# A change to a kernel

A Trainium2 kernel in Tile. Each change is traced through the code before it is run; then its result is given, and at the end why.

## The inputs

From the reference program:

~~~python
D_MODEL = 1024
BATCH = 1
SEQ = 512
DEPTH = 1
D_MIX = D_MODEL
ATT_HEADS = 8
ATT_KV_HEADS = 2
ATT_HEAD_DIM = 64
WINDOW = 128
ATT_BLOCK = 128
GLA_HEADS = 4
GLA_DK = 64
GLA_DV = 128
GLA_GATE_RANK = 16
GLA_TAU = 16.0
GLA_CHUNK = 64
PEER_HEADS = 8
PEER_QDIM = 256
N_KEYS = 128
N_EXPERTS = N_KEYS * N_KEYS
PEER_TOPK = 16
PEER_BLOCK = 128
NORM_EPS = 1e-6
ATT_Q_W = ATT_HEADS * ATT_HEAD_DIM
ATT_KV_W = ATT_KV_HEADS * ATT_HEAD_DIM
GLA_QK_W = GLA_HEADS * GLA_DK
GLA_V_W = GLA_HEADS * GLA_DV
IN_SIZES = (ATT_Q_W, ATT_KV_W, ATT_KV_W, GLA_QK_W, GLA_QK_W, GLA_V_W, GLA_V_W, GLA_GATE_RANK)
IN_WIDTH = sum(IN_SIZES)
CHUNK = 64
Q_BLOCK = 128
EPS = 1e-6
D_FF = 2816
N_MOD = 9
MLA_HEADS = 8
MLA_Q_RANK = 768
MLA_KV_RANK = 256
MLA_NOPE = 128
MLA_ROPE = 64
MLA_V = 128
ROPE_THETA = 10000.0
GDN_HEADS = 8
GDN_DK = 128
GDN_DV = 128
CONV_W = 4
N_BRANCH = 2
D_IN = sum(IN_SPLITS)
_drawn_inputs = setup_inputs
def setup_inputs(seed=0):
    out = dict(first_inputs(seed))
    for name, value in second_inputs(seed + 1).items():
        if name != "x":
            out[name + "_2"] = value
    return out
def setup_inputs(seed=0):
    import zlib
    import numpy as np
    out = dict(_drawn_inputs(seed))
    spreads = {}
    factors = {'b_ada': 3.802,
     'norm1_w': 8.0,
     'attn_sinks': 64.0,
     'gla_gate_bias': 8.0,
     'gla_norm_w': 8.0,
     'norm2_w': 8.0,
     'peer_wq': 3.906,
     'peer_subkeys': 3.896,
     'peer_u': 4.333,
     'peer_v': 3.869,
     'final_norm_w': 2.813,
     'b_ada_2': 7.28,
     'g_ffn1_2': 7.25,
     'g_mix_2': 6.02,
     'g_q_lat_2': 8.0,
     'w_uq_2': 3.418,
     'g_kv_lat_2': 8.0,
     'g_gdn_out_2': 8.0,
     'g_ffn2_2': 7.564}
    for name, (base, spread) in spreads.items():
        noise = np.random.default_rng([zlib.crc32(name.encode()), seed]).standard_normal(out[name].shape)
        drawn = base * np.exp(spread * noise) if base else spread * noise
        out[name] = __import__('jax').numpy.asarray(drawn.astype(out[name].dtype))
    for name, factor in factors.items():
        out[name] = (out[name] * factor).astype(out[name].dtype)
    return out
~~~

## The kernel

This version passes the check below. Parts that the changes do not touch are left out, as marked.

~~~python
import math
from contextlib import ExitStack
from itertools import chain
import numpy as np
import concourse.bass as bass
import concourse.tile as tile
from concourse import mybir
F32 = mybir.dt.float32
F32R = mybir.dt.float32r
F16 = mybir.dt.float16
U32 = mybir.dt.uint32
I32 = mybir.dt.int32
AF = mybir.ActivationFunctionType
OP = mybir.AluOpType
AX = mybir.AxisListType
S = 512
D = 1024
NT = 4
TD = 384
NTG = TD // 32
NF = 64
EPS = 1e-6
NEG = -1e30
GLA_LEVELS = (32, 16, 8, 4, 2, 1)
GDN_LEVELS = (2, 4, 8, 16)
HALVES = (slice(0, 256), slice(256, 512))
VEC = {}
_o = 0
for _n, _w in (("b_ada", 48), ("norm1", 8), ("norm2", 8), ("final", 8), ("b_ada2", 72), ("g_ffn1", 8),
               ("g_mix", 8), ("g_q", 6), ("g_kv", 2), ("g_ffn2", 8), ("g_final", 8), ("gla_norm", 1),
               ("gla_bias", 2), ("g_gdn", 1), ("conv", 96), ("dt_bias", 1), ("a_log", 1), ("sinks", 8)):
    VEC[_n] = (_o, _w)
    _o += _w
NVEC = _o
def _consts():
    p = np.arange(128)[:, None]
    f = np.arange(128)[None, :]
    c = {}
    c["ident"] = (p == f).astype(np.float32)
    prev = np.where(f > p, 0.0, NEG)
    cur = np.where(f <= p, 0.0, NEG)
    c["attmask"] = np.concatenate([prev, cur], 1).astype(np.float32)
    t = np.arange(S)[None, :] * np.ones((128, 1))
    c["reset"] = (t % 64 != 0).astype(np.float32)
    i = np.arange(64)[None, :]
    c["caus64"] = np.where(p % 64 <= i, 0.0, NEG).astype(np.float32)
    i = np.arange(32)[None, :]
    c["m1T"] = -((p % 32 // 2 == i // 2) & (p % 2 == 0) & (i % 2 == 1)).astype(np.float32)
    c["i32"] = (p % 32 == i).astype(np.float32)
    for s in GDN_LEVELS:
        c[f"w{s}"] = ((p % 32 // (2 * s) == i // (2 * s)) & (p % (2 * s) >= s) & (i % (2 * s) < s)).astype(np.float32)
    c["swap"] = (f == np.where(p % 64 < 32, p + 32, p - 32)).astype(np.float32)
    inv = np.float32(10000.0) ** (-np.arange(0, 64, 2, dtype=np.float32) / np.float32(64))
    ang = np.arange(S, dtype=np.float32)[:, None] * inv[None, :].astype(np.float32)
    cos, sin = np.cos(ang).T, np.sin(ang).T
    c["cos"] = np.concatenate([cos] * 4, 0).astype(np.float32)
    c["sin"] = np.concatenate([-sin, sin] * 2, 0).astype(np.float32)
    c["thr"] = np.broadcast_to(np.array([0, 16, 24, 32, 40, 44, 48, 52] + list(range(56, 64))), (128, 16)).astype(np.float32)
    c["iota"] = np.broadcast_to(f, (128, 128)).astype(np.float32)
    gm = [((p // (2 * L) == f // (2 * L)) & (p % (2 * L) < L) & (f % (2 * L) >= L)) for L in GLA_LEVELS]
    gm.append(p == f)
    return c, np.concatenate(gm, 1).astype(np.uint32)
CST, GMASK = _consts()
COFF = {}
_o = 0
for _n, _a in CST.items():
    COFF[_n] = (_o, _a.shape[1])
    _o += _a.shape[1]
NCST = _o
class Kern:
    def __init__(self, tc, ctx, I, out):
        self.tc, self.nc, self.ctx, self.I, self.out = tc, tc.nc, ctx, I, out
        E = ctx.enter_context
        self.weng = self.wr = self.ps = None
        self.cp = E(tc.tile_pool(name="cp", bufs=1))
        self.wp = E(tc.tile_pool(name="wp", bufs=1))
        self.dp = E(tc.tile_pool(name="dp", bufs=1, space=bass.MemoryType.DRAM))
        cp = self.cp
        self.xT = cp.tile([128, 8, S], F32, name="xT")
        self.hhi = cp.tile([128, 8, S], F32R, name="hhi")
        self.hlo = cp.tile([128, 8, S], F32R, name="hlo")
        self.vec = cp.tile([128, NVEC], F32, name="vec")
        self.ident = cp.tile([128, 128], F32, name="ident")
        self.ones = cp.tile([128, 2], F32, name="ones")
        self.mod1 = cp.tile([128, 48], F32, name="mod1")
        self.mod2 = cp.tile([128, 72], F32, name="mod2")
        self.modc = cp.tile([128, 64], F32, name="modc")
    def pool(self, name, bufs):
        return self.tc.tile_pool(name=name, bufs=bufs, reuse_waits="tile")
    def banks(self, **n):
        assert sum(n.values()) <= 8
        if self.ps is not None:
            self.ps_open.close()
        self.ps_open = self.ctx.enter_context(ExitStack())
        p = self.ps_open.enter_context(self.tc.tile_pool(name="ps", bufs=1, space=bass.MemoryType.PSUM,
                                                         reuse_waits="tile"))
        self.ps = (p, n)
    def bank(self, tag):
        p, n = self.ps
        return p.tile([128, 512], F32, name="ps_" + tag, tag=tag, bufs=n[tag])
    def v(self, name, i=None):
        o, w = VEC[name]
        return self.vec[:, o:o + w] if i is None else self.vec[:, o + i:o + i + 1]
    def cload(self, pool, name):
        o, w = COFF[name]
        t = pool.tile([128, w], F32, name="c_" + name)
        self.nc.sync.dma_start(t, self.I["cst"][:, o:o + w])
        return t
    def split(self, hi, lo, src, eng=None):
        self.nc.scalar.copy(hi, src)
        if eng is self.nc.gpsimd:
            eng.tensor_sub(lo, src, hi.bitcast(F32))
        else:
            self.nc.vector.tensor_sub(lo, src, hi.bitcast(F32))
    def ring(self, bufs):
        if self.wr is not None:
            self.wr_open.close()
        self.wr_open = self.ctx.enter_context(ExitStack())
        self.wr = self.wr_open.enter_context(self.tc.tile_pool(name="wr", bufs=bufs, side="right", reuse_waits="tile"))
    def wload(self, src, cols=1024):
        nc = self.nc
        raw = self.wp.tile([128, 1024], F32, name="wraw", bufs=3)
        nc.sync.dma_start(raw[:, :cols], src)
        hi = self.wr.tile([128, 1024], F32R, name="whi")
        lo = self.wr.tile([128, 1024], F32R, name="wlo")
        self.split(hi[:, :cols], lo[:, :cols], raw[:, :cols], self.weng)
        return hi, lo
    def mm3(self, ps, w, c0, xhi, xlo, start, stop):
        nc = self.nc
        hi, lo = w[0][:, c0:c0 + 128], w[1][:, c0:c0 + 128]
        nc.tensor.matmul(ps, hi, xhi, start=start, stop=False)
        nc.tensor.matmul(ps, hi, xlo, start=False, stop=False)
        nc.tensor.matmul(ps, lo, xhi, start=False, stop=stop)
    def proj(self, src, hi, lo, kt=8, tag="mm", w=None):
        w = w or self.wload(src.rearrange("p k m -> p (k m)"), kt * 128)
        ps = self.bank(tag)
        n = hi.shape[2]
        for k in range(kt):
            self.mm3(ps[:, :n], w, k * 128, hi[:, k, :], lo[:, k, :], k == 0, k == kt - 1)
        return ps
    def proj_group(self, srcs, tags, hi, lo, kt=8):
        self.weng = self.nc.gpsimd
        ws = [self.wload(s.rearrange("p k m -> p (k m)"), kt * 128) for s in srcs]
        self.weng = None
        ps = [self.bank(t) for t in tags]
        for k in range(kt):
            for w, o in zip(ws, ps):
                self.mm3(o, w, k * 128, hi[:, k, :], lo[:, k, :], k == 0, k == kt - 1)
        return ps
    def rsqrt(self, pool, out, x, n, tag="rs"):
        nc = self.nc
        y = pool.tile([128, 32], F32, name=tag + "_y", bufs=2)
        u = pool.tile([128, 32], F32, name=tag + "_u", bufs=2)
        a = pool.tile([128, 32], F32, name=tag + "_a", bufs=2)
        y, u, a = y[:, :n], u[:, :n], a[:, :n]
        nc.vector.tensor_scalar(y.bitcast(I32), x.bitcast(I32), -0.5, 1597463007.0, op0=OP.mult, op1=OP.add)
        nc.vector.tensor_scalar(u, x, -0.5, None, op0=OP.mult)
        for i in range(3):
            nc.vector.tensor_mul(a, u, y)
            nc.vector.tensor_mul(a, a, y)
            nc.vector.scalar_tensor_tensor(out if i == 2 else y, a, 1.5, y, op0=OP.add, op1=OP.mult)
    def colsum(self, pst, c0, sq, n_step=1):
        for n in range(NT):
            c = c0 + n * n_step
            self.nc.tensor.matmul(pst[:, c:c + 1], sq[:, n * 128:(n + 1) * 128], self.ones[:, :1],
                                  start=True, stop=True)
    def rowbc(self, ps, cols):
        for n in range(NT):
            self.nc.tensor.transpose(ps[:, n * 128:(n + 1) * 128], cols[:, n:n + 1].to_broadcast([128, 128]),
                                     self.ident)
    def rstd_row(self, pool, tiles, dim, eps=EPS):
        nc = self.nc
        acc = None
        for i, x in enumerate(tiles):
            sq = pool.tile([128, S], F32, name="n_sq", bufs=3)
            nc.scalar.activation(sq, x, AF.Square)
            if acc is None:
                acc = pool.tile([128, S], F32, name="n_acc", bufs=1)
                first = sq
            elif i == 1:
                nc.vector.tensor_add(acc, first, sq)
            else:
                nc.vector.tensor_add(acc, acc, sq)
        pst = self.bank("c")
        self.colsum(pst, 0, acc)
        ss = pool.tile([128, 4], F32, name="n_ss", bufs=2)
        nc.vector.tensor_scalar(ss, pst[:, :4], 1.0 / dim, eps, op0=OP.mult, op1=OP.add)
        r = pool.tile([128, 4], F32, name="n_r", bufs=2)
        self.rsqrt(pool, r, ss, 4)
        ps = self.bank("c")
        self.rowbc(ps, r)
        return ps
    def norm_mod(self, x, hi, lo, A, B):
        nc, n = self.nc, x.shape[1]
        with self.pool("nm", 2) as p:
            R = self.rstd_row(p, [x[:, k, :] for k in range(n)], 128 * n)
            for k in range(n):
                self.mod_tile(p, x[:, k, :], hi[:, k, :], lo[:, k, :], A[:, k:k + 1],
                              None if B is None else B[:, k:k + 1], R)
    def mod_tile(self, p, x, hi, lo, a, b, R):
        nc = self.nc
        t = p.tile([128, S], F32, name="n_t", bufs=2)
        nc.vector.scalar_tensor_tensor(t, x, a, R, op0=OP.mult, op1=OP.mult)
        if b is None:
            self.split(hi, lo, t)
        else:
            nc.scalar.activation(hi, t, AF.Identity, bias=b)
            nc.vector.scalar_tensor_tensor(lo, t, b, hi.bitcast(F32), op0=OP.add, op1=OP.subtract)
    def half_norm(self):
        self.hn_open = self.ctx.enter_context(ExitStack())
        self.hn = self.hn_open.enter_context(self.tc.tile_pool(name="hn", bufs=1, side="right", reuse_waits="tile"))
        return self.hn.tile([128, S], F32, name="h_acc", bufs=1)
    def half_add(self, acc, m, sl=slice(0, S)):
        nc = self.nc
        if m == 0:
            nc.scalar.activation(acc[:, sl], self.xT[:, m, sl], AF.Square)
            return
        sq = self.hn.tile([128, S], F32, name="h_sq", bufs=2)[:, sl]
        nc.scalar.activation(sq, self.xT[:, m, sl], AF.Square)
        nc.vector.tensor_add(acc[:, sl], acc[:, sl], sq)
    def half_stat(self, acc, sl):
        nc = self.nc
        pst = self.bank("c")
        for n in range(2):
            nc.tensor.matmul(pst[:, n:n + 1], acc[:, sl][:, n * 128:(n + 1) * 128], self.ones[:, :1],
                             start=True, stop=True)
        ss = self.hn.tile([128, 2], F32, name="h_ss", bufs=2)
        nc.vector.tensor_scalar(ss, pst[:, :2], 1.0 / D, EPS, op0=OP.mult, op1=OP.add)
        r = self.hn.tile([128, 2], F32, name="h_r", bufs=2)
        self.rsqrt(self.hn, r, ss, 2, "h")
        return r
    def half_row(self, r):
        R = self.bank("c")
        for n in range(2):
            self.nc.tensor.transpose(R[:, n * 128:(n + 1) * 128], r[:, n:n + 1].to_broadcast([128, 128]), self.ident)
        return R[:, :256]
    def tail(self, ws, tags, hi, lo, gate, acc, srcs=()):
        ps = [self.bank(t) for t in tags]
        kt = len(hi)
        self.weng = self.nc.gpsimd
        self.next_w = [self.wload(s.rearrange("p k m -> p (k m)")) for s in srcs]
        self.weng = None
        for z, sl in enumerate(HALVES):
            for m, w, o in zip(range(8 - len(ws), 8), ws, ps):
                for k in range(kt):
                    self.mm3(o[:, sl], w, k * 128, hi[k][:, sl], lo[k][:, sl], k == 0, k == kt - 1)
                x = self.xT[:, m, sl]
                self.nc.vector.scalar_tensor_tensor(x, o[:, sl], gate[:, m:m + 1], x, op0=OP.mult, op1=OP.add)
                self.half_add(acc, m, sl)
            if z == 0:
                r = self.half_stat(acc, sl)
        return acc, r
    def after_tail(self, state, tags, A, B):
        nc = self.nc
        acc, r = state
        ps = [self.bank(t) for t in tags]
        for z, sl in enumerate(HALVES):
            R = self.half_row(r)
            for k in range(8):
                t = self.hn.tile([128, 256], F32, name="h_t", bufs=2)
                hi, lo, b = self.hhi[:, k, sl], self.hlo[:, k, sl], B[:, k:k + 1]
                nc.vector.scalar_tensor_tensor(t, self.xT[:, k, sl], A[:, k:k + 1], R, op0=OP.mult, op1=OP.mult)
                nc.scalar.activation(hi, t, AF.Identity, bias=b)
                nc.vector.scalar_tensor_tensor(lo, t, b, hi.bitcast(F32), op0=OP.add, op1=OP.subtract)
                for w, o in zip(self.next_w, ps):
                    self.mm3(o[:, sl], w, k * 128, hi, lo, k == 0, k == 7)
                if z == 0 and k == 1:
                    r = self.half_stat(acc, HALVES[1])
        self.hn_open.close()
        return ps
    def ada_setup(self, pool, name):
        nc = self.nc
        c = pool.tile([128, D], F32, name="cb", bufs=1)
        src = self.I[name]
        nc.sync.dma_start(c, bass.AP(tensor=src.tensor, offset=src.offset, ap=[[0, 128], [1, D]]))
        nc.scalar.activation(c, c, AF.Silu)
        return c
    def ada_tile(self, pool, cs, src, bias, dst, m, eng=None, ring=None):
        nc = self.nc
        raw = (self.wp.tile([128, 1024], F32, name="wraw", bufs=3) if ring is None else
               ring.tile([128, 1024], F32, name="araw", bufs=2))
        nc.sync.dma_start(raw, src[m])
        d = dst[:, m:m + 1]
        if eng is nc.gpsimd:
            prod = raw if ring is not None else pool.tile([128, D], F32, name="ada_prod", bufs=1)
            eng.tensor_mul(prod, raw, cs)
        else:
            nc.vector.scalar_tensor_tensor(raw, raw, 1.0, cs, op0=OP.mult, op1=OP.mult, accum_out=d)
        def rest():
            if eng is nc.gpsimd:
                ins = nc.scalar.activation(prod, prod, AF.Copy, accum_out=d)
                if ring is not None:
                    self.tc.keep_in_program_order(ins)
            nc.gpsimd.tensor_add(d, d, bias[:, m:m + 1])
        return rest
    def ada_steps(self, pool, cs, src, bias, dst, tiles, on_dve=1, ring=None):
        rest = None
        if isinstance(cs, str):
            cs = self.ada_setup(pool, cs)
        for i, m in enumerate(tiles):
            eng = self.nc.vector if i % on_dve == on_dve - 1 else self.nc.gpsimd
            new = self.ada_tile(pool, cs, src, bias, dst, m, eng, ring)
            if rest:
                rest()
            rest = new
            yield
        if rest:
            rest()
    def amul(self, o, w, scale, n=8):
        r = self.modc[:, o:o + n]
        self.nc.vector.scalar_tensor_tensor(r, scale, 1.0, w, op0=OP.add, op1=OP.mult)
        return r
    def resid(self, m, ps, gate):
        self.nc.vector.scalar_tensor_tensor(self.xT[:, m, :], ps, gate, self.xT[:, m, :], op0=OP.mult, op1=OP.add)
    def run(self):
        nc, tc, I = self.nc, self.tc, self.I
        nc.vector.memset(self.ones, 1.0)
        with self.pool("ada1", 1) as pa:
            for k in range(0, 8, 2):
                nc.sync.dma_start(self.xT[:, k:k + 2, :], I["x"][:, k:k + 2, :])
                if k == 4:
                    cs = self.ada_setup(pa, "c")
            nc.sync.dma_start(self.vec, I["vec"])
            o, w = COFF["ident"]
            nc.sync.dma_start(self.ident, I["cst"][:, o:o + w])
            self.side = self.ada_steps(pa, cs, I["w_ada"], self.v("b_ada"), self.mod1, range(16, 40), 1)
            state = self.mix1(pa, cs)
            for _ in self.side:
                pass
        self.peer(state)
        self.second()
    def mix1(self, pa, cs):
        nc, tc, I = self.nc, self.tc, self.I
        with self.pool("m1", 1) as p:
            A = [p.tile([128, 4, S], F32R, name=n) for n in ("mAhi", "mAlo")]
            kT = p.tile([128, 2, S], F32, name="g_kT")
            qT = p.tile([128, 2, S], F32, name="g_qT")
            vt = p.tile([128, 4, NT, 128], F32, name="g_vt")
            b = p.tile([128, 2, S], F32, name="g_b")
            self.ring(4)
            self.banks(mm=2, a=2, b=2, c=1, o=1)
            with self.pool("m1f", 1) as q:
                ps = self.first_tiles(q, pa, cs)
            with self.pool("m1a", 1) as q:
                fill = self.gla_inputs(q, kT, qT, vt, b)
                self.attention(q, *A, ps, fill)
            with self.pool("m1g", 1) as q:
                G = [q.tile([128, 4, S], F32R, name=n) for n in ("mGhi", "mGlo")]
                self.banks(mm=2, a=2, b=2, c=2)
                begun = []
                src = [I["w_out"][m][:, 4:8].rearrange("p k m -> p (k m)") for m in range(8)]
                def begin():
                    for m in range(2):
                        w, o = self.wload(src[m], 512), self.bank("mm")
                        for k in range(2):
                            self.mm3(o, w, k * 128, G[0][:, k, :], G[1][:, k, :], k == 0, False)
                        begun.append((w, o))
                with self.pool("m1h", 1) as r:
                    gate = [r.tile([128, S], F32, name=f"g_gate{h}") for h in range(4)]
# ... lines 360 to 381 left out
    def mix1_fill(self, gate, hi, lo):
        nc, I = self.nc, self.I
        for h in range(4):
            pg = self.proj(I["w_in"][15 + h], self.hhi, self.hlo)
            nc.scalar.activation(gate[h], pg, AF.Tanh, scale=0.5)
            nc.vector.scalar_tensor_tensor(gate[h], gate[h], 1.0, pg, op0=OP.add, op1=OP.mult)
            yield
            for m in (2 * h, 2 * h + 1):
                self.resid(m, self.proj(I["w_out"][m][:, 0:4], hi, lo, kt=4), self.mod1[:, 16 + m:17 + m])
                next(self.side, None)
                yield
    def gla_inputs(self, q, kT, qT, vt, b):
        nc, I = self.nc, self.I
        reset = self.cload(q, "reset")
        gup = q.tile([16, 256], F32, name="gup")
        nc.sync.dma_start(gup, I["gate_up"])
        gl = q.tile([16, S], F32, name="glr")
        nc.scalar.copy(gl, self.proj(I["w_in"][6], self.hhi, self.hlo)[:16])
        z = q.tile([128, 2, S], F32, name="g_z")
        e = q.tile([128, 2, S], F32, name="g_e")
# ... lines 402 to 412 left out
        for i in range(2):
            nc.scalar.copy(kT[:, i, :], self.proj(I["w_in"][7 + i], self.hhi, self.hlo))
            yield
            nc.scalar.mul(qT[:, i, :], self.proj(I["w_in"][9 + i], self.hhi, self.hlo), 0.125)
            yield
        for h in range(4):
            gv = q.tile([128, S], F32, name="g_gv", bufs=1)
            nc.scalar.copy(gv, self.proj(I["w_in"][11 + h], self.hhi, self.hlo))
            pv = self.bank("c")
            for n in range(NT):
# ... lines 423 to 425 left out
    def first_tiles(self, p, pa, cs):
        nc, I = self.nc, self.I
        R = self.rstd_row(p, [self.xT[:, k, :] for k in range(8)], D)
        ps = [self.bank(t) for t in ("mm", "a", "b") for _ in range(2)]
        A = self.modc[:, 0:8]
        for k in range(8):
            rest = [self.ada_tile(pa, cs, I["w_ada"], self.v("b_ada"), self.mod1, m, eng)
                    for m, eng in ((k, nc.gpsimd), (8 + k, nc.vector))]
            raw = p.tile([128, 768], F32, name="f_raw", bufs=2)
            nc.sync.dma_start(raw, I["w_in_k"][k])
            whi = p.tile([128, 768], F32R, name="f_whi", bufs=2)
            wlo = p.tile([128, 768], F32R, name="f_wlo", bufs=2)
            nc.scalar.copy(whi, raw)
            nc.vector.tensor_sub(wlo, raw, whi.bitcast(F32))
            for r in rest:
                r()
            a, b = A[:, k:k + 1], self.mod1[:, k:k + 1]
            nc.vector.scalar_tensor_tensor(a, self.mod1[:, 8 + k:9 + k], 1.0, self.v("norm1", k),
                                           op0=OP.add, op1=OP.mult)
            self.mod_tile(p, self.xT[:, k, :], self.hhi[:, k, :], self.hlo[:, k, :], a, b, R)
            for m in range(6):
                self.mm3(ps[m], (whi, wlo), m * 128, self.hhi[:, k, :], self.hlo[:, k, :], k == 0, k == 7)
        return ps
    def attention(self, q, mhi, mlo, ps, fill):
        nc, I = self.nc, self.I
        mask = self.cload(q, "attmask")
        akT = q.tile([128, S], F32, name="akT")
        avT = q.tile([128, S], F32, name="avT")
        aqT = q.tile([128, 4, S], F32, name="aqT")
# ... lines 455 to 458 left out
        vt = q.tile([128, NT, 128], F32, name="vt")
# ... lines 460 to 464 left out
        for n in range(NT):
# ... lines 466 to 469 left out
            P = q.tile([128, 8, 256], F32, name="attP", bufs=2)
            mx = q.tile([128, 8], F32, name="att_mx", bufs=2)
# ... lines 472 to 484 left out
            ng = q.tile([128, 8], F32, name="att_ng", bufs=2)
            nc.vector.tensor_scalar(ng, mx, -1.0, None, op0=OP.mult)
            es = q.tile([128, 8], F32, name="att_es", bufs=2)
            nc.vector.tensor_add(es, self.v("sinks"), ng)
            nc.scalar.activation(es, es, AF.Exp)
            sm = q.tile([128, 8], F32, name="att_sm", bufs=2)
# ... lines 491 to 494 left out
            rc = q.tile([128, 8], F32, name="att_rc", bufs=2)
# ... lines 496 to 502 left out
            for g in range(2):
                gs = slice(g * 64, g * 64 + 64)
                for kb in range(nb):
# ... lines 506 to 509 left out
                    PT = q.tile([128, 512], F32, name="attPT", bufs=3)
# ... lines 511 to 515 left out
    def gla(self, q, kT, qT, vt, b, gate, mhi, mlo, fill, begin):
        nc, I = self.nc, self.I
        T = 1.0 / 16.0
        gmask = q.tile([128, 7, 128], U32, name="gmask")
        nc.sync.dma_start(gmask.rearrange("p a b -> p (a b)"), I["gmask"])
        gn = q.tile([128, 1], F32, name="g_gn")
        nc.vector.tensor_scalar(gn, self.v("gla_norm"), 0.5, None, op0=OP.mult)
        eb = q.tile([128, 2, S], F32, name="g_eb")
        qE = q.tile([128, 2, S], F32, name="g_qE")
        att = {}
        for i in range(2):
            nc.scalar.activation(eb[:, i, :], b[:, i, :], AF.Exp, scale=T)
            nc.vector.tensor_mul(qE[:, i, :], qT[:, i, :], eb[:, i, :])
            d = q.tile([128, S], F32, name="g_d", bufs=2)
# ... lines 530 to 536 left out
            kt = q.tile([128, NT, 128], F32, name="g_kt", bufs=1)
# ... lines 538 to 546 left out
            St = q.tile([128, 8, 128], F32, name="g_S", bufs=1)
            for c in range(1, 8):
                n, e = divmod(c - 1, 2)
                U = pU[e][:, n * 128:(n + 1) * 128]
# ... lines 551 to 556 left out
            for hh in range(2):
                att[i, hh] = q.tile([128, NT, 128], F32, name=f"g_att{i}{hh}")
                nc.gpsimd.memset(att[i, hh], 0.0)
            for li in range(7):
                if li < 6:
                    L = GLA_LEVELS[li]
                    d = q.tile([128, S], F32, name="g_d", bufs=2)
# ... lines 564 to 570 left out
                    kl = ql = q.tile([128, S], F32, name="g_kl", bufs=3)
# ... lines 572 to 589 left out
            go = q.tile([128, 2, S], F32, name="g_go", bufs=2)
# ... lines 591 to 610 left out
            for hh in range(2):
                sq = q.tile([128, S], F32, name="g_d", bufs=2)
                nc.scalar.activation(sq, go[:, hh, :], AF.Square)
                self.colsum(pst, 4 * hh, sq)
            ss = q.tile([128, 8], F32, name="g_ss")
            nc.vector.tensor_scalar(ss, pst[:, :8], 1.0 / 128, EPS, op0=OP.mult, op1=OP.add)
            r = q.tile([128, 8], F32, name="g_r")
            self.rsqrt(q, r, ss, 8)
            for hh in range(2):
                h = 2 * i + hh
                R = self.bank("b")
# ... lines 622 to 625 left out
    def peer(self, state):
        nc, tc, I = self.nc, self.tc, self.I
        self.act_d = self.dp.tile([NF // 4, 128, 4 * TD], F32, name="act_d")
        self.G_d = self.dp.tile([NTG, 128, 128 * 32], F32, name="G_d")
        with ExitStack() as st:
            gp = st.enter_context(self.pool("pga", 1))
            self.idx = [gp.tile([128, 128], I32, name=f"gidx{i}") for i in range(2)]
            self.gate0 = gp.tile([128, 128], F32, name="gate0")
            self.htok = gp.tile([128, D], F32, name="htok")
            self.gacc = gp.tile([128, D], F32, name="gacc")
            ga = self.gather_steps(gp)
            self.banks(mm=2, a=2, b=2, c=2)
            with self.pool("pe", 1) as p:
                A = self.amul(8, self.v("norm2"), self.mod1[:, 32:40])
                first = self.after_tail(state, ("mm", "mm", "b"), A, self.mod1[:, 24:32])
                self.ring(4)
                tabs = [p.tile([128, TD, 2], F16, name=f"tab{i}") for i in range(4)]
# ... lines 643 to 653 left out
    def hidden(self, i2, out):
        ps = self.proj(self.I["peer_u"][i2], self.hhi[:, :, 128:], self.hlo[:, :, 128:])
        self.nc.scalar.activation(out, ps[:, :TD], AF.Gelu)
    def peer_u(self, p):
        for g in range(NF // 4):
            a = p.tile([128, 4, TD], F32, name="act", bufs=2)
            for j in range(4):
                self.hidden(4 * g + j, a[:, j, :])
                if j == 3:
                    self.nc.scalar.dma_start(self.act_d[g], a.rearrange("p a b -> p (a b)"))
                yield
    def gather(self, gp, src, z, k):
        g = gp.tile([128, D], F32, name="grow", bufs=4)
        self.nc.gpsimd.indirect_dma_start(out=g, out_offset=None, in_=src,
                                          in_offset=bass.IndirectOffsetOnAxis(ap=self.idx[z][:, k:k + 1], axis=0))
        return g
    def gather_steps(self, gp):
        nc, keep = self.nc, self.tc.keep_in_program_order
        hid = gp.tile([128, 128], F32, name="hid0")
        for k in range(128):
            g = self.gather(gp, self.I["peer_u_rows"], 0, k)
            junk = gp.tile([128, D], F16, name="gjunk", bufs=1)
# ... lines 676 to 690 left out
    def gather_out(self, gp):
        nc = self.nc
        for i in range(2):
            pt = self.bank("mm")
            for j in range(4):
                m = 4 * i + j
                nc.tensor.transpose(pt[:, j * 128:(j + 1) * 128], self.gacc[:, m * 128:(m + 1) * 128], self.ident)
            for j in range(4):
                m = 4 * i + j
                x = self.xT[:, m, 0:128]
                nc.vector.scalar_tensor_tensor(x, pt[:, j * 128:(j + 1) * 128], self.mod1[:, 40 + m:41 + m], x,
                                               op0=OP.mult, op1=OP.add)
    def top16(self, q, vals, v16, i16, w):
        nc = self.nc
        rest = q.tile([128, w], F32, name=f"tk_rest{w}", bufs=2)
        nc.vector.max(v16[:, 0:8], vals)
        nc.vector.max_index(i16[:, 0:8], v16[:, 0:8], vals)
        nc.vector.match_replace(rest, v16[:, 0:8], vals, -3.0e38)
        nc.vector.max(v16[:, 8:16], rest)
        nc.vector.max_index(i16[:, 8:16], v16[:, 8:16], rest)
    def peer_topk(self, q, tabs, u, first):
        nc, I = self.nc, self.I
        sk = q.tile([128, 16, 128], F32, name="subk")
        nc.sync.dma_start(sk, I["subkeys"])
        rows = [self.cload(q, "thr"), self.cload(q, "iota")[:, :16]]
        thr, io16 = [q.tile([128, 16], F16, name=f"row{i}") for i in range(2)]
        for t, f in zip((thr, io16), rows):
            nc.vector.tensor_copy(t, f)
        tv = q.tile([128, NT, 16, 16], F32, name="tv")
        ti = q.tile([128, NT, 16, 16], U32, name="ti")
        with self.pool("ptq", 1) as r:
# ... lines 722 to 725 left out
            for hp in range(16):
# ... lines 727 to 729 left out
                qT = r.tile([128, S], F32, name="pqT", bufs=2)
                nc.scalar.copy(qT, first[hp] if hp < 3 else self.proj(None, self.hhi, self.hlo, w=ahead[hp]))
                pz = self.bank("a")
                for n in range(NT):
                    nc.tensor.matmul(pz[:, n * 128:(n + 1) * 128], qT[:, n * 128:(n + 1) * 128], sk[:, hp, :],
                                     start=True, stop=True)
                sc = r.tile([128, NT, 128], F32, name="psc", bufs=6)
# ... lines 737 to 741 left out
                if hp == 5:
                    for i in range(2):
                        pt = self.bank("b")
                        for j in range(4):
                            k = 4 * i + j
                            t = q.tile([128, 128], F32, name="ht0", bufs=2)
                            nc.vector.tensor_add(t, self.hhi[:, k, 0:128].bitcast(F32), self.hlo[:, k, 0:128].bitcast(F32))
                            nc.tensor.transpose(pt[:, j * 128:(j + 1) * 128], t, self.ident)
                        nc.scalar.copy(self.htok[:, i * 512:(i + 1) * 512], pt)
# ... lines 751 to 753 left out
        with self.pool("ptc", 1) as r:
            for n in range(NT):
                v4 = tv[:, n].rearrange("p (h two) a -> p h two a", two=2)
                i4 = ti[:, n].rearrange("p (h two) a -> p h two a", two=2)
                cand = r.tile([128, 8, 64], F32, name="cand", bufs=2)
# ... lines 759 to 762 left out
                bv = r.tile([128, 8, 16], F32, name="bv", bufs=2)
                bp = r.tile([128, 8, 16], U32, name="bp", bufs=2)
# ... lines 765 to 768 left out
                pf = r.tile([128, 8, 16], F32, name="pf", bufs=2)
                nc.vector.tensor_copy(pf, bp)
                m = [r.tile([128, 8, 16], F32, name=f"pm{i}", bufs=2) for i in range(3)]
# ... lines 772 to 774 left out
                mb = r.tile([128, 8, 16], U32, name="mb", bufs=2)
                nc.vector.tensor_add(mb, m[0], m[2])
                nc.vector.tensor_tensor(mb, bp, mb, op=OP.bitwise_and)
                fi = r.tile([128, 2, 8, 16], F32, name="fi", bufs=2)
                for z, (pos, row, cmp) in enumerate(((pf, thr, OP.is_ge), (mb, io16, OP.is_equal))):
                    p2 = r.tile([128, 128, 2], F16, name="p2", bufs=2)
                    nc.vector.tensor_copy(p2, pos.rearrange("p a b -> p (a b)")[:, :, None].to_broadcast([128, 128, 2]))
                    key = r.tile([128, 8, 16], F16, name="key", bufs=2)
                    nc.vector.tensor_copy(key, i4[:, :, z, :])
                    if z == 0:
                        step = r.tile([128, 8, 16], F16, name="step", bufs=2)
# ... lines 786 to 788 left out
                    eq = r.tile([128, 128, 16], F16, name="eq", bufs=2)
# ... lines 790 to 799 left out
                e = r.tile([128, 8, 16], F32, name="gexp", bufs=2)
                nc.vector.tensor_tensor(e, bv, bv[:, :, 0:1].to_broadcast([128, 8, 16]), op=OP.subtract)
                nc.scalar.activation(e, e, AF.Exp)
                s = r.tile([128, 8], F32, name="gsum", bufs=2)
# ... lines 804 to 826 left out
    def peer_gates(self, q, tabs, u, ga):
        nc = self.nc
        iota = self.cload(q, "iota")
        io = q.tile([128, 128], F16, name="io16")
        nc.vector.tensor_copy(io, iota)
        TB = 16
        pair = lambda t: t.rearrange("p t (a b) -> p t a b", b=2)
        iop = io.rearrange("p (a b) -> p a b", b=2)[:, None].to_broadcast([128, TB, 64, 2])
        for tg in range(NTG):
            Gs = q.tile([128, 128, 32], F32, name="Gs", bufs=2)
            for th in range(2):
                t0 = tg * 32 + th * TB
                tb = lambda z: tabs[z][:, t0:t0 + TB, None, :].to_broadcast([128, TB, 64, 2])
                E1 = q.tile([128, TB, 128], F16, name="E1", bufs=2)
                E2 = q.tile([128, TB, 128], F16, name="E2", bufs=1)
                Eh = q.tile([128, TB, 128], F16, name="Eh", bufs=2)
                El = q.tile([128, TB, 128], F16, name="El", bufs=2)
# ... lines 844 to 860 left out
    def peer_v(self, p, gp, ga):
        nc, I = self.nc, self.I
        acc = [self.bank(t) for t in "abc" for _ in range(2)]
        def gates(g, name):
            G = p.tile([128, NTG, 4, 32], F32, name=name, bufs=2)
            nc.sync.dma_start(G.rearrange("p t a b -> p t (a b)"),
                              self.G_d[:, :, g * 128:(g + 1) * 128].rearrange("t p f -> p t f"))
            return G
        self.nv = 0
        def operands(e, act, G):
            w = self.wload(I["peer_v"][e])
            h = p.tile([128, TD], F32, name="vh", bufs=2)
            nc.vector.tensor_mul(h.rearrange("p (a b) -> p a b", b=32),
                                 act.rearrange("p (a b) -> p a b", b=32), G[:, :, e % 4, :])
            hi = p.tile([128, TD], F32R, name="vhi", bufs=3)
            lo = p.tile([128, TD], F32R, name="vlo", bufs=3)
            self.split(hi, lo, h)
            return hi, lo, w
        def value(*tiles):
            first, last = self.nv == 0, self.nv + len(tiles) == 128
            self.nv += len(tiles)
            for d in range(2):
                for t in range(3):
                    ts, ds = slice(t * 128, t * 128 + 128), slice(d * 512, d * 512 + 512)
                    o = acc[2 * t + d]
                    for i, (hi, lo, w) in enumerate(tiles):
                        nc.tensor.matmul(o, hi[:, ts], w[0][:, ds], start=first and i == 0, stop=False)
                        nc.tensor.matmul(o, hi[:, ts], w[1][:, ds], start=False, stop=False)
                        nc.tensor.matmul(o, lo[:, ts], w[0][:, ds], start=False, stop=last and i == len(tiles) - 1)
        stored, direct = list(range(NF)), list(range(NF, 128))
        def ahead(n):
            if n < 64:
                if direct[n] % 4 == 0:
                    self.dG = gates(direct[n] // 4, "vG1")
                da = p.tile([128, TD], F32, name="da", bufs=4)
                self.hidden(direct[n], da)
                new.append((da, self.dG))
# ... lines 898 to 900 left out
        for n in range(64):
# ... lines 902 to 904 left out
            if e % 4 == 0:
                sa = p.tile([128, 4, TD], F32, name="va", bufs=2)
# ... lines 907 to 922 left out
        for d in range(2):
            for t in range(3):
                o = p.tile([128, 512], F32, name="vo", bufs=2)
# ... lines 926 to 934 left out
    def second(self):
# ... lines 936 to 942 left out
        w = [I["w1" + z][f] for f in range(3) for z in ("_gate", "_up")]
        first = self.proj_group(w, ("mm", "mm", "a", "a", "b", "b"), self.hhi, self.hlo)
        with self.pool("ada2", 1) as pa:
            cs = self.ada_setup(pa, "c2")
# ... lines 947 to 954 left out
        A = self.amul(32, self.v("g_ffn2"), m2[:, 56:64])
# ... lines 956 to 958 left out
        with self.pool("fn2", 1) as p:
            for z, sl in enumerate(HALVES):
                R = self.half_row(r)
                for j in range(2):
                    o = p.tile([128, 4, 256], F32, name="fo", bufs=2)
# ... lines 964 to 970 left out
    def two_norms(self):
        nc = self.nc
        w = self.v("final")
        A = self.amul(16, self.v("g_ffn1"), self.mod2[:, 8:16])
        A2 = self.modc[:, 40:48]
        nc.vector.tensor_mul(A2, A, w)
        with self.pool("fn1", 1) as p:
            w2 = p.tile([128, 8, 2], F32, name="t_w2")
# ... lines 979 to 981 left out
            for k in range(8):
                sq = p.tile([128, S], F32, name="t_sq", bufs=3)
                nc.scalar.activation(sq, self.xT[:, k, :], AF.Square)
                nc.tensor.matmul(sums, w2[:, k, :], sq, start=k == 0, stop=k == 7)
            row = p.tile([2, S], F32, name="t_row")
            nc.scalar.mul(row, sums, 1.0 / D)
# ... lines 988 to 991 left out
            ss = p.tile([128, 8], F32, name="t_ss")
            nc.vector.tensor_scalar(ss[:, 4:8], both[:, 1], EPS, None, op0=OP.add)
            nc.vector.scalar_tensor_tensor(ss[:, 0:4], ss[:, 4:8], EPS, both[:, 0], op0=OP.mult, op1=OP.add)
            r = p.tile([128, 8], F32, name="t_r")
            self.rsqrt(p, r, ss, 8)
            R = self.bank("c")
            self.rowbc(R, r[:, 0:4])
            for k in range(8):
                self.mod_tile(p, self.xT[:, k, :], self.hhi[:, k, :], self.hlo[:, k, :], A2[:, k:k + 1],
                              self.mod2[:, k:k + 1], R)
            R1 = self.bank("b")
# ... lines 1003 to 1006 left out
    def ffn(self, name, gate, first, n_tail, srcs=(), before=lambda: None):
        nc, tc, I = self.nc, self.tc, self.I
        G = len(first) // 2
        with self.pool("ff", 1) as p:
            for c0, cn in ((0, 8), (8, 8), (16, 6)):
                H = []
                for f in range(c0, c0 + cn):
                    pg = first[2 * f] if f < G else self.proj(I[name + "_gate"][f], self.hhi, self.hlo)
                    sg = p.tile([128, S], F32, name="f_sg", bufs=2)
                    nc.scalar.activation(sg, pg, AF.Silu)
                    pu = first[2 * f + 1] if f < G else self.proj(I[name + "_up"][f], self.hhi, self.hlo)
                    nc.vector.tensor_mul(sg, sg, pu)
                    hi = p.tile([128, S], F32R, name="f_hi", bufs=11)
                    lo = p.tile([128, S], F32R, name="f_lo", bufs=11)
# ... lines 1021 to 1042 left out
    def mix2(self, gate, state):
        nc, tc, I = self.nc, self.tc, self.I
        with ExitStack() as st:
            A = self.amul(24, self.v("g_mix"), self.mod2[:, 32:40])
# ... lines 1047 to 1049 left out
            ohi = p.tile([128, 8, S], F32R, name="ohi")
            olo = p.tile([128, 8, S], F32R, name="olo")
            ym = self.dp.tile([8, 128, S], F32, name="ym_d")
            tg = self.dp.tile([8, 128, S], F32, name="tg_d")
            with self.pool("ml", 1) as q:
                self.mla(q, ohi, olo, first)
            with self.pool("mg1", 1) as q:
                for m in range(8):
                    y = q.tile([128, S], F32, name="y_mla", bufs=3)
# ... lines 1059 to 1064 left out
            with self.pool("mg2", 1) as q:
                yhi = q.tile([128, 8, S], F32R, name="yhi")
                ylo = q.tile([128, 8, S], F32R, name="ylo")
                first = self.proj_group([I["w_o_gdn"][m] for m in range(4)], ("mm", "mm", "a", "a"), ohi, olo)
                for m in range(8):
                    t = q.tile([128, S], F32, name="tg", bufs=3)
                    nc.sync.dma_start(t, tg[m])
                    y = q.tile([128, S], F32, name="ym", bufs=3)
# ... lines 1073 to 1087 left out
    def branch_gates(self, q, ym, tg):
        nc = self.nc
        for m in range(16):
            pg = self.proj(self.I["w_in2"][42 + m], self.hhi, self.hlo)
            t = q.tile([128, S], F32, name="bg_t", bufs=2)
            nc.scalar.activation(t, pg, AF.Tanh, scale=0.5)
            if m < 8:
                y = q.tile([128, S], F32, name="bg_y", bufs=1)
                nc.sync.dma_start(y, ym[m])
                nc.vector.scalar_tensor_tensor(t, t, 1.0, y, op0=OP.add, op1=OP.mult)
            nc.scalar.dma_start(ym[m] if m < 8 else tg[m - 8], t)
            yield
    def mla(self, q, ohi, olo, first):
        nc, tc, I = self.nc, self.tc, self.I
        qhi = q.tile([128, 6, S], F32R, name="qhi")
        qlo = q.tile([128, 6, S], F32R, name="qlo")
        khi = q.tile([128, 2, S], F32R, name="khi")
        klo = q.tile([128, 2, S], F32R, name="klo")
        kpe = q.tile([128, S], F32, name="kpe")
# ... lines 1107 to 1109 left out
        def rope(r, ps, out):
            t = r.tile([128, S], F32, name="rp_t", bufs=2)
            nc.scalar.copy(t, ps)
            pw = self.bank("c")
            nc.tensor.matmul(pw, swap, t, start=True, stop=True)
            u = r.tile([128, S], F32, name="rp_u", bufs=2)
            nc.vector.tensor_mul(u, pw, sin)
            nc.vector.tensor_mul(t, t, cos)
            nc.vector.tensor_add(out, t, u)
        def keys_values(r, h, w):
            kn = r.tile([128, S], F32, name="kn", bufs=2)
            vT = r.tile([128, S], F32, name="vT", bufs=1)
            for z, dst in enumerate((kn, vT)):
                ps = self.bank("mm")
                for k in range(2):
                    self.mm3(ps, w, ((h % 2) * 4 + z * 2 + k) * 128, khi[:, k, :], klo[:, k, :], k == 0, k == 1)
                nc.scalar.copy(dst, ps)
            return kn, vT
        wkv = lambda h: self.wload(I["w_ukv"][h // 2].rearrange("p a b -> p (a b)"))
        with self.pool("mlq", 1) as r:
            lat = r.tile([128, 8, S], F32, name="lat")
            for i, k in enumerate((6, 7, 0, 1, 2, 3, 4, 5)):
                nc.scalar.copy(lat[:, k, :], first[i] if i < 3 else self.proj(I["w_in2"][k], self.hhi, self.hlo))
                if k == 3:
                    self.norm_mod(lat[:, 6:8, :], khi, klo, self.v("g_kv"), None)
            self.norm_mod(lat[:, 0:6, :], qhi, qlo, self.v("g_q"), None)
            rope(r, self.proj(I["w_in2"][8], self.hhi, self.hlo), kpe)
            w0 = wkv(0)
            kv0 = keys_values(q, 0, w0)
        with self.pool("mlh", 1) as r:
            self.mla_heads(r, qhi, qlo, kpe, rope, keys_values, wkv, w0, kv0, ohi, olo)
    def mla_heads(self, q, qhi, qlo, kpe, rope, keys_values, wkv, w, kv, ohi, olo):
        nc, I = self.nc, self.I
        scale = 192.0 ** -0.5
        for h in range(8):
# ... lines 1145 to 1149 left out
            if h % 2 == 0:
                qpe = q.tile([128, S], F32, name="qpe", bufs=2)
                rope(q, self.proj(I["w_uq"][8 + h // 2], qhi, qlo, kt=6), qpe)
            qn = q.tile([128, S], F32, name="qn", bufs=2)
            nc.scalar.copy(qn, self.proj(I["w_uq"][h], qhi, qlo, kt=6))
            vt = q.tile([128, NT, 128], F32, name="vt", bufs=2)
# ... lines 1156 to 1161 left out
            for n in range(NT):
# ... lines 1163 to 1168 left out
                st = q.tile([128, 4], F32, name="ml_st", bufs=3)
                nc.vector.tensor_reduce(st[:, 0:1], pS[:, :nk], AX.X, OP.max)
                nc.vector.tensor_scalar(st[:, 1:2], st[:, 0:1], -scale, None, op0=OP.mult)
                P = q.tile([128, S], F32, name="mlP", bufs=2)
# ... lines 1173 to 1179 left out
                PT = q.tile([128, S], F32, name="mlPT", bufs=2)
# ... lines 1181 to 1185 left out
    def gdn(self, q, ohi, olo, fill):
# ... lines 1187 to 1189 left out
        TM = q.tile([128, NT, 128], F32, name="d_TM")
        with self.pool("gr", 1) as r:
            reset = self.cload(r, "reset")
            R = r.tile([128, S], F32, name="d_R")
            nc.vector.memset(R, 0.0)
            pab = self.proj(I["w_in2"][9], self.hhi, self.hlo)
            z = r.tile([8, S], F32, name="d_z")
            e = r.tile([8, S], F32, name="d_e")
            na = r.tile([8, 1], F32, name="d_na")
# ... lines 1199 to 1215 left out
        cf = q.tile([128, 3, NT, 8], F32, name="d_cf")
# ... lines 1217 to 1220 left out
        gh = q.tile([128, 1], F32, name="d_gh")
# ... lines 1222 to 1226 left out
    def gdn_heads(self, q, TM, cf, gh, const, ohi, olo, fill):
        nc, I = self.nc, self.I
        T = lambda name, bufs=1: q.tile([128, S], F32, name=name, bufs=bufs)
        T64 = lambda name, bufs=1: q.tile([128, NT, 64], F32, name=name, bufs=bufs)
        T32 = lambda name, bufs=1: q.tile([128, NT, 32], F32, name=name, bufs=bufs)
        v4 = lambda t: t.rearrange("p (n k) -> p n k", n=NT)
        chunks = [(n, e, slice(e * 64, e * 64 + 64)) for n in range(NT) for e in range(2)]
        G = [slice(32 * g, 32 * g + 32) for g in range(4)]
        in64 = lambda g: slice(32 * (g % 2), 32 * (g % 2) + 32)
        def silu2(dst, src):
            t = T("d_t", 2)
            nc.scalar.activation(t, src, AF.Tanh, scale=0.5)
            nc.vector.scalar_tensor_tensor(dst, t, 1.0, src, op0=OP.add, op1=OP.mult)
        XT64 = [q.tile([128, NT, 64], F32, name=f"d_XT64{i}") for i in range(2)]
        for t in XT64:
            nc.gpsimd.memset(t, 0.0)
        for h in range(8):
            qkv = []
            for z in range(3):
                raw = q.tile([128, 3 + S], F32, name="d_raw", bufs=2)
                nc.vector.memset(raw[:, 0:3], 0.0)
                nc.scalar.copy(raw[:, 3:], self.proj(I["w_in2"][10 + 4 * h + z], self.hhi, self.hlo))
                acc = T("d_acc", 6)
                w = lambda j: self.v("conv", 4 * (8 * z + h) + j)
# ... lines 1251 to 1256 left out
            sz = T("d_sz", 2)
            silu2(sz, self.proj(I["w_in2"][13 + 4 * h], self.hhi, self.hlo))
            ss = q.tile([128, 8], F32, name="d_ss", bufs=2)
            pt = []
            for z, x in enumerate((q2, k2)):
# ... lines 1262 to 1265 left out
                for n in range(NT):
                    sq = q.tile([128, 128], F32, name="d_sq", bufs=1)
                    nc.scalar.activation(sq, pt[z][:, n * 128:(n + 1) * 128], AF.Square,
                                         accum_out=ss[:, 4 * z + n:4 * z + n + 1])
            nc.vector.tensor_scalar(ss, ss, 0.25, EPS, op0=OP.mult, op1=OP.add)
            r = q.tile([128, 8], F32, name="d_r", bufs=2)
# ... lines 1272 to 1275 left out
            cfk = q.tile([128, 3, NT], F32, name="d_cfk", bufs=2)
# ... lines 1277 to 1289 left out
            kq = q.tile([128, 8, 2, 64], F32, name="d_kq", bufs=1)
            for z, x, c in ((1, q2, rq), (0, k2, cfk[:, 2])):
                R = self.bank("b")
# ... lines 1293 to 1297 left out
            C = T64("d_C")
            nc.gpsimd.tensor_tensor(C, const["caus64"][:, None, :].to_broadcast([128, NT, 64]),
                                    TM[:, :, h:h + 1].to_broadcast([128, NT, 64]), op=OP.subtract)
            LT = T64("d_LT")
# ... lines 1302 to 1308 left out
            wq = q.tile([128, NT, 256], F32, name="d_wq", bufs=2)
# ... lines 1310 to 1317 left out
            AT = T64("d_AT", 2)
            nc.vector.tensor_mul(AT, LT, pkq[:, :, 0, :])
            X, XT = T32("d_X"), T32("d_XT", 2)
# ... lines 1321 to 1327 left out
            for s in GDN_LEVELS:
# ... lines 1329 to 1331 left out
                W = T32("d_W", 2)
# ... lines 1333 to 1338 left out
            XC = XT64[h % 2]
# ... lines 1340 to 1343 left out
            W = T32("d_W2", 1)
# ... lines 1345 to 1368 left out
            for c, (n, e, es) in enumerate(chunks):
# ... lines 1370 to 1378 left out
                if c < 7:
                    nc.tensor.matmul(pd[:, 128:256], kd[es, ts], new[es, ts], start=True, stop=True)
                    S2 = q.tile([128, 128], F32, name="d_S", bufs=3)
# ... lines 1382 to 1390 left out
            ss = q.tile([128, 4], F32, name="d_sso", bufs=2)
            for n in range(NT):
                sq = q.tile([128, 128], F32, name="d_sqo", bufs=1)
                nc.scalar.activation(sq, ot[:, n * 128:(n + 1) * 128], AF.Square, accum_out=ss[:, n:n + 1])
            nc.vector.tensor_scalar(ss, ss, 1.0 / 128, EPS, op0=OP.mult, op1=OP.add)
            r = q.tile([128, 4], F32, name="d_ro", bufs=2)
# ... lines 1397 to 1407 left out
def _tiles(W):
    K, N = W.shape
    return np.ascontiguousarray(W.reshape(K // 128, 128, N // 128, 128).transpose(2, 1, 0, 3))
def _cols(a, n=128):
    return a.reshape(-1, n).T
def prepare(**inp):
# ... lines 1414 to 1419 left out
    def put(name, arr):
        o, w = VEC[name]
        arr = np.asarray(arr)
        vec[:arr.shape[0], o:o + w] = arr.reshape(arr.shape[0], w)
# ... lines 1424 to 1444 left out
    W = a["w_in"][0]
# ... lines 1446 to 1448 left out
    W = np.concatenate([W[:, o[1]:o[2]], W[:, o[2]:o[3]], aq, gl, W[:, o[4]:o[5]], W[:, o[3]:o[4]],
# ... lines 1450 to 1453 left out
    W = a["w_out"][0]
# ... lines 1455 to 1467 left out
    W = a["w_in_2"][0]
# ... lines 1469 to 1474 left out
    W = a["w_uq_2"][0].reshape(768, 8, 192)
    d["w_uq"] = _tiles(np.concatenate([W[:, :, :128].reshape(768, 1024), W[:, :, 128:].reshape(768, 512)], 1))
    W = _tiles(a["w_ukv_2"][0])
# ... lines 1478 to 1482 left out
def build(nc, arrays, out_shape=(128, 8, S)):
    I = {k: nc.dram_tensor("in_" + k, v.shape, mybir.dt.from_np(v.dtype), kind="ExternalInput").ap()
         for k, v in arrays.items()}
    out = nc.dram_tensor("out_0_dram", out_shape, F32, kind="ExternalOutput").ap()
    with tile.TileContext(nc) as tc, ExitStack() as ctx:
        Kern(tc, ctx, I, out).run()
def kernel(**inputs):
    import concourse.bacc as bacc
    from concourse.bass_utils import run_bass_kernel_spmd
    arrays = prepare(**inputs)
    nc = bacc.Bacc("TRN2", target_bir_lowering=False, num_devices=1)
    build(nc, arrays)
    r = run_bass_kernel_spmd(nc, [{"in_" + k: v for k, v in arrays.items()}], core_ids=[0])
    o = np.asarray(r.results[0]["out_0_dram"])
    return np.ascontiguousarray(o.transpose(2, 1, 0).reshape(1, S, D))
~~~

## The check

Each version is built for the chip and then run in the instruction-level simulator with its race detector on. The run must end, and the outputs must be finite and agree with the reference within bounds. A version can fail by a data race, a semaphore race, a deadlock, NaN or inf, wrong values, a read of memory that it has not written, or a refusal by the build. The simulator fills memory that was never written with NaN and refuses most reads of bytes that still belong to an earlier tile. Tile gives a tile its slot at its first write; tiles of one tag take their slots in the order in which the code first writes them, while other ready work may be reordered; a deadlock over slots is found when the kernel is built.

## Change 1, to the kernel above

~~~diff
--- before.py
+++ after.py
@@ -19,6 +19,7 @@
 TD = 384
 NTG = TD // 32
 NF = 64
+PAD = 8
 EPS = 1e-6
 NEG = -1e30
 GLA_LEVELS = (32, 16, 8, 4, 2, 1)
@@ -77,8 +78,8 @@
         self.dp = E(tc.tile_pool(name="dp", bufs=1, space=bass.MemoryType.DRAM))
         cp = self.cp
         self.xT = cp.tile([128, 8, S], F32, name="xT")
-        self.hhi = cp.tile([128, 8, S], F32R, name="hhi")
-        self.hlo = cp.tile([128, 8, S], F32R, name="hlo")
+        self.hhi = cp.tile([128, 8, S + PAD], F32R, name="hhi")[:, :, :S]
+        self.hlo = cp.tile([128, 8, S + PAD], F32R, name="hlo")[:, :, :S]
         self.vec = cp.tile([128, NVEC], F32, name="vec")
         self.ident = cp.tile([128, 128], F32, name="ident")
         self.ones = cp.tile([128, 2], F32, name="ones")
@@ -121,8 +122,8 @@
         nc = self.nc
         raw = self.wp.tile([128, 1024], F32, name="wraw", bufs=3)
         nc.sync.dma_start(raw[:, :cols], src)
-        hi = self.wr.tile([128, 1024], F32R, name="whi")
-        lo = self.wr.tile([128, 1024], F32R, name="wlo")
+        hi = self.wr.tile([128, 1024 + PAD], F32R, name="whi")
+        lo = self.wr.tile([128, 1024 + PAD], F32R, name="wlo")
         self.split(hi[:, :cols], lo[:, :cols], raw[:, :cols], self.weng)
         return hi, lo
     def mm3(self, ps, w, c0, xhi, xlo, start, stop):
~~~

### Trace

1. Hunks in order.
 - `PAD = 8` adds a constant. No printed name collides with it.
 - `hhi` and `hlo` become `[128, 8, 520]` F32R tiles in pool `cp`, each bound to the view `[:, :, :S]`, shape `[128, 8, 512]`, row step 520 elements.
 - `whi` and `wlo` in the `wr` ring become `[128, 1032]`. Tags and `bufs` stay, and the `split` line still writes `[:, :cols]`. No bank, semaphore or instruction is added.

2. Does the view behave like the tile? Consumers use `self.hhi[:, k, :]`, `self.hhi[:, k, sl]`, `self.hhi[:, :, 128:]` and `self.hhi[:, k, 0:128].bitcast(F32)`. `hidden` already passes a sliced view to `proj`, which slices it again with `hi[:, k, :]`, and `half_add` slices a tile at creation with `[:, sl]`. In `proj`, `n = hi.shape[2]` gives 512 from the view, so `ps[:, :n]` stays at one 2 KiB bank. In `hidden` it is 384. Had the padded tile been kept, n would be 520; the `[:, :, :S]` closes that.

3. Are pad bytes read? Row k occupies elements 520k to 520k+511. For k=0 that is 0..511, for k=3 1560..2071, for k=7 3640..4151 of 4160. The pads are 512..519 and so on, never named. Writers: `mod_tile` and `after_tail` write `self.hhi[:, k, ...]` at the same view, in full rows or two halves of 256. Each read range in printed code lies in a written one.

4. Operand legality. The last dim has step 1, and the row start is 2080k bytes, a multiple of 4, meeting the element alignment rule that the Trainium skill gives for SBUF. No printed line flattens `hhi` across k, which the new step would forbid; the left-out lines of mix1, mla, gdn and others cannot be checked for that. `bitcast(F32)` keeps the 4-byte size. Dim 0 still steps one row of the tile.

5. Weights. `mm3` reads `w[0][:, c0:c0+128]`; with kt=8, c0 runs from 0 to 896 in steps of 128, ending at 1024. With kt=6 the end is 768, written by `cols=768`; with kt=4 it is 512. `keys_values` has c0 = ((h%2)*4+z*2+k)*128, at most 896. `peer_v` reads `w[0][:, ds]` up to 1024. Columns 1024..1031 are never touched. `first_tiles` passes its own `whi` of 768 columns, unaltered. Same tag means equal-sized slots; tags, `bufs` and the order of first writes stay, so the tiles take their slots in the same order as before.

6. Space. Growth: 2 × 8 × 8 × 4 = 512 B in `cp`, and with `ring(4)` 2 × 4 × 32 = 256 B; 768 B together. GLA phase by printed tiles, old: `cp` 51584 (three 16384, vec 1176, ident 512, ones 8, mods 736); wraw 12288; ring 32768; `ada1` cb and `ada_prod` 8192; `m1` 36864; G 16384; gates 8192. Subtotal 166272. GLA tiles: gmask 3584, eb, qE, `g_d` and `g_S` 4 × 4096, kt 2048, four att 8192, kl 6144, go 8192, small ones about 840: 45384. Total 211656.

7. The limit by the Trainium skill is about 208 KiB. New total 212424, a few hundred bytes below it, before small-tile padding of perhaps a hundred bytes. This closes on the printed tiles, though narrowly; the left-out lines of gla and mix1 could hold more.

8. Peer gates: 63872 + 32768 + pga 28672 + tabs 6144 + act 12288 + gates 62208 = 205952, plus 768 is 206720; room remains. In `mla`, `mlh` comes to about 209840 with a ring of 4, so 210608 after the change. `mlq` with `lat`, the rope tiles and `nm` all counted at once reaches about 212670, and 213440 with the growth. Does that overflow? `nm` closes before `rope` runs, so its 13120 B and the 8192 B of rope tiles need not coexist, and the ring size set in `second` and mix2 is not printed. This total cannot be formed; it remains a doubt.

9. Ordering. No access moves engine or changes its neighbours; the tiles keep single identities, so dependencies follow them as before. Nothing is seen that could race or deadlock.

10. Weighing. Values are unaltered and no unwritten byte is read. The riskiest new access is `proj` over the padded `hhi`, closed by `[:, :, :S]`, which makes `hi.shape[2]` 512. The only live risk is a build refusal for space in `mlq` or GLA, possible but not shown. The forecast is a pass.

Verdict before the run: it passes the check (chance of passing: 73 in 100).

### Result

The version was refused by the build.

~~~text
ValueError: Not enough space for pool "nm" with 12.875 kb per partition, max_allocated=0 in MemoryType.SB. There was 12.1875 kb per partition left
  Pool allocated at kernel.py:196
  line 1495, in kernel: build(nc, arrays)
  line 1488, in build: with tile.TileContext(nc) as tc, ExitStack() as ctx:
~~~

## Trying a fix

The message says that `nm` asks 12.875 kb, 13184 bytes, with 12.1875 kb, 12480 bytes, left: 704 short. The request is `n_sq` 6144, `n_acc` 2048, `n_t` 4096, `n_ss` and `n_r` 128, and the three `rsqrt` tags 768. The printed calls of `norm_mod` stand inside `mlq`, whose `lat` and rope tiles stay counted while `nm` is open, contrary to step 8. The change adds 512 bytes through `hhi` and `hlo` and, with a ring likely of 4, 256 through `whi` and `wlo`. Without those 768, 64 bytes were spare. A repair must free 704 bytes there. `n_sq` can give 2048: only `first` and the second square are live together, and later squares are used singly. Narrowing the `rsqrt` tiles to four columns frees only 576.

~~~diff
--- before.py
+++ after.py
@@ -174,5 +174,5 @@
         acc = None
         for i, x in enumerate(tiles):
-            sq = pool.tile([128, S], F32, name="n_sq", bufs=3)
+            sq = pool.tile([128, S], F32, name="n_sq", bufs=2)
             nc.scalar.activation(sq, x, AF.Square)
             if acc is None:
~~~

`nm` falls to 11136 bytes against 12480 left, with every pad kept. Two slots suffice: the third square waits only for the first add, which needs the two already written, so no slot cycle forms, and the values stay the same. The remaining risk is space in a pool opened later, such as the heads of `mla` or `gdn`, whose left-out tiles and ring size cannot be counted. The printed totals there leave room, so a pass is likelier. Chance of passing: 80 in 100.

The patched version was refused by the build.

~~~text
ValueError: Not enough space for pool "gdh" with 71.4375 kb per partition, max_allocated=0 in MemoryType.SB. There was 71.28125 kb per partition left
  Pool allocated at kernel.py:1224
  line 1495, in kernel: build(nc, arrays)
  line 1488, in build: with tile.TileContext(nc) as tc, ExitStack() as ctx:
~~~

### A second try, on top of the first

The first fault is gone: `nm` is placed, and a space fault behind it now shows. The message says that `gdh`, opened at line 1224, asks 71.4375 kb, 73152 bytes, with 71.28125 kb, 72992 bytes, left: 160 short. The pads still hold 512 bytes in `cp` and likely 256 in the ring, so without them it would fit. `gdh` likely serves `gdn_heads`, whose `d_ss` and `d_r`, then `d_sso` and `d_ro`, feed left-out calls likely of `rsqrt` on that pool. `rsqrt` takes three [128, 32] tiles at two slots, 768 bytes, yet uses only `n` columns: 8 or 4 there, one 32-byte unit. Sizing them by `n` leaves 192, freeing 576 for each tag prefix, where 160 are needed. It also mends the same waste in every other pool passed to `rsqrt`, without fewer slots anywhere.

~~~diff
--- before.py
+++ after.py
@@ -151,7 +151,7 @@
     def rsqrt(self, pool, out, x, n, tag="rs"):
         nc = self.nc
-        y = pool.tile([128, 32], F32, name=tag + "_y", bufs=2)
-        u = pool.tile([128, 32], F32, name=tag + "_u", bufs=2)
-        a = pool.tile([128, 32], F32, name=tag + "_a", bufs=2)
+        y = pool.tile([128, n], F32, name=tag + "_y", bufs=2)
+        u = pool.tile([128, n], F32, name=tag + "_u", bufs=2)
+        a = pool.tile([128, n], F32, name=tag + "_a", bufs=2)
         y, u, a = y[:, :n], u[:, :n], a[:, :n]
         nc.vector.tensor_scalar(y.bitcast(I32), x.bitcast(I32), -0.5, 1597463007.0, op0=OP.mult, op1=OP.add)
~~~

If `gdh` holds the `rsqrt` tiles, its request falls by at least 576 bytes against 160 missing. The slices `[:, :n]` now cover whole tiles, and slot counts and instructions stay. The risk is another tight pool after `gdh`, such as `ff`, whose ring size is not printed, or `rsqrt` tiles kept elsewhere. A pass is likelier. Chance of passing: 82 in 100.

The patched version passed the check.

The run confirms that the two edits together fit every pool and keep the values. That `gdh` holds the `rsqrt` tiles was a guess at left-out lines; the passing build fits it. The patch cures the fault, and nothing was run on a chip. It keeps every pad and gives up the third `n_sq` slot, an overlap. That edit is still needed: 576 bytes alone leave `nm` 128 short. No printed place needs another mend. The first try said that the printed totals leave room for the heads of `mla` and `gdn`; no total for `gdn` had been formed, and the second refusal came there.

## Why change 1 failed

The rule, which the messages bear out, is that a pool must fit whole in what the open pools leave, whichever of its tiles are in use at that moment. Before the change, small margins protected both pools: 64 bytes in `mlq`, and up to 608 around `gdh` if the ring there is also 4. The second shortage follows the same rule in another nest, which no step of the trace summed. Mending one nest therefore says nothing of the next: slots given up in `nm` return no byte to `gdh`, because `nm` is closed by then, while the growth lies in pools that stay open around both.

On a chip. The build refuses this version, so no program exists and nothing reaches a chip.

The trace in hindsight. Step 8 went wrong. It reached 213440 B for `mlq`, above the limit of about 208 KiB of step 7, then withdrew it with "`nm` closes before `rope` runs". That assumed a pool grows as its tiles are used.

The tiles `rp_t` and `rp_u` belong to pool `r`, which is open around the `norm_mod` calls. A fresh sum from printed shapes, with a ring of 4 and `swap`, `cos` and `sin` in `q`, leaves 12640 B with the 8192 B of rope tiles counted and 20832 B without. The message says 12480 B, so they were reserved; 160 B stay unexplained.

Step 8's 13120 B for `nm` is also 64 B low, since `n_ss` and `n_r` take 32 B each, not 16.

The trace formed no total for the heads of `gdn`, where the second refusal came. Most of their tiles are printed, but the left-out lines keep that sum from being closed.

Steps 2 to 5 found no wrong index, and the passing run contradicts none of them. Step 10 called the `mlq` shortage possible but not shown, although the sum of step 8 already exceeded the limit. It also named `mlq` and GLA as the only risk, which left out `gdh`. Neither message names a GLA pool. The patched version fits there, but its `rsqrt` tiles are smaller, so its pass does not test the total of step 7.

To carry over. When long-lived tiles are padded in a kernel that nearly fills SBUF, add up each nest of open pools with every tag of an open pool counted in full, including tiles written only after an inner pool closes, and round small tiles up to 32 bytes. After mending one nest, sum the others as well: the growth is charged to each.
